# A change to a kernel

A Trainium2 kernel in raw Bass. Each change is traced through the code before it is run; then its result is given, and at the end why.

## The inputs

From the reference program:

~~~python
D_MODEL = 1024
BATCH = 1
SEQ = 256
DEPTH = 1
DEC_BATCH = 8
DEC_SEQ = 8
PAST_LEN = 2048
PAGE_SIZE = 128
D_CONF = D_MODEL
CONF_KERNEL = 31
D_SSM = D_MODEL
SSM_HEAD_DIM = 64
SSM_HEADS = D_SSM // SSM_HEAD_DIM
SSM_GROUPS = 2
SSM_HPG = SSM_HEADS // SSM_GROUPS
SSM_STATE = 128
SSM_CONV = 4
SSD_CHUNK = 128
XBC_DIM = D_SSM + 2 * SSM_GROUPS * SSM_STATE
D_MIX = D_CONF + D_SSM
IN_COLS = 2 * D_CONF + D_SSM + XBC_DIM + SSM_HEADS
MOE_GROUPS = 4
EXPERTS_PER_GROUP = 8
N_EXPERTS = MOE_GROUPS * EXPERTS_PER_GROUP
TOP_K_INNER = 2
D_EXPERT = D_MODEL // 2
EPS = 1e-6
kernel_name = 'hymba_conformer_ssd_hmoe_step'
~~~

The reference program's inputs, by name, type and shape:

~~~text
x_prompt: float32 [1, 256, 1024]
x_sample: float32 [8, 8, 1024]
state_conf_conv: float32 [1, 8, 30, 1024]
state_ssm_conv: float32 [1, 8, 3, 1536]
state_ssm: float32 [1, 8, 16, 64, 128]
ln_mix: float32 [1, 1024]
w_in: float32 [1, 1024, 4624]
conf_dw_w: float32 [1, 31, 1024]
conf_dw_b: float32 [1, 1024]
conf_ln_g: float32 [1, 1024]
conf_ln_b: float32 [1, 1024]
ssm_conv_w: float32 [1, 4, 1536]
ssm_conv_b: float32 [1, 1536]
ssm_dt_bias: float32 [1, 16]
ssm_a_log: float32 [1, 16]
ssm_d: float32 [1, 16]
ssm_norm_g: float32 [1, 1024]
w_out: float32 [1, 2048, 1024]
ln_ffn: float32 [1, 1024]
router_group_w: float32 [1, 1024, 4]
router_group_b: float32 [1, 4]
router_expert_w: float32 [1, 4, 1024, 8]
router_expert_b: float32 [1, 4, 8]
expert_w_gate: float32 [1, 32, 1024, 512]
expert_w_up: float32 [1, 32, 1024, 512]
expert_w_down: float32 [1, 32, 512, 1024]
ln_final: float32 [1024]
~~~

## The kernel

This version passes the check below. Parts that the changes do not touch are left out, as marked.

~~~python
from contextlib import ExitStack
import concourse.bass as bass
from concourse import mybir
ALU = mybir.AluOpType
ACT = mybir.ActivationFunctionType
AX = mybir.AxisListType
F32 = mybir.dt.float32
I32 = mybir.dt.int32
P = 128
D = 1024
KD = D // P
TP = 256
NB, TB = 8, 8
TS = NB * TB
T = TP + TS
TILES = [(0, 128), (128, 128), (256, 64)]
# ... lines 17 to 23 left out
XC_N = XBC // P
C_UA, C_UB, C_Z, C_X, C_DT = 0, D, 2 * D, 3 * D, 3 * D + XBC
# ... lines 26 to 30 left out
NE, EG, NG = 32, 8, 4
FE = 512
CAP = 64
MAXPASS = T // CAP
NC_POOL = 6
BIG = 8192.0
R = 6
UNIT = 4096
UNITS = ["ub0", "ua0", "ub1", "ua1", "x0", "x1", "x2", "z0", "z1", "o0", "o1", "o2", "o3"]
# ... lines 40 to 45 left out
EXPERT = expert_units()
# ... lines 47 to 50 left out
def bank_jobs():
    jobs = [(("xt", r, q), "dve") for r in range(3) for q in range(2)]
    for half in range(2):
        for c0 in (4 * half, 4 * half + 2):
# ... lines 55 to 84 left out
    jobs += [(("yos",), "dve"), (("yoT",), "dve")]
    for c in range(2):
        jobs += [(("sts", c, q), "dve") for q in range(2)]
    jobs += [((name,), "act") for name in ("rms4", "rms14", "rms", "rms1")]
    for c in range(2, NC):
        jobs += [(("sts", c, q), "dve") for q in range(2)]
    jobs += [(("out", 0, q), "dve") for q in range(2)] + [(("out", 1, 0), "dve")]
# ... lines 92 to 98 stand in the diff
N_CONV = J[("ac", 0)]
# ... lines 100 to 108 stand in the diff
    until.update({name: len(JOBS) for name in OUT_JOBS})
    until[("mean",)] = J[("seg", 0, 2)]
    banks, prev, last, held, own = [], [], {}, {}, {}
    b = -1
    for n, (name, _) in enumerate(JOBS):
        for wide in aside.get(n, []):
            k = 3 + OUT_JOBS.index(wide) if wide in OUT_JOBS else fixed.get(wide, (b + 1) % 8)
# ... lines 116 to 131 left out
def moe_jobs():
    tokens = lambda i: [("tokens", (i, h), "xgt", 2 * i + h + 1) for h in range(2)]
    down = lambda i: [("down", 2 * i + j, "yo", 2 * i + j + 1) for j in range(2)]
    jobs = tokens(0)
# ... lines 136 to 140 left out
MOE_JOBS = moe_jobs()
M = {(kind, at): n for n, (kind, at, _, _) in enumerate(MOE_JOBS)}
# ... lines 143 to 146 left out
def build(nc, A, O):
    hn_dram = nc.dram_tensor("hn_scratch", (T, D), F32).ap()
    with ExitStack() as ctx:
        def sb(name, shape, dt=F32):
            return ctx.enter_context(nc.sbuf_tensor(name, shape, dt))
        sems = {}
        def S(name):
            if name not in sems:
                sems[name] = ctx.enter_context(nc.semaphore("s_" + name))
            return sems[name]
        bank = [ctx.enter_context(nc.psum_tensor(f"bank{i}", [P, 512], F32)) for i in range(8)]
        ring = sb("ring", [P, R, UNIT])
        xv = sb("x_v_y", [P, 3 * D + 2 * NC * T])
# ... lines 160 to 170 left out
        zf, vf, xcf, yf = flat(zz), vy[:, 0:NC * T], xcx[:, 0:XC_N * T], vy[:, NC * T:]
        ident = sb("ident", [P, P])
        masks = sb("masks", [P, 5 * P])
        tri, later, before, ones = (masks[:, P * i:P * i + P] for i in range(4))
# ... lines 175 to 180 left out
        lnffn = sb("lnffn", [P, KD])
# ... lines 182 to 235 left out
        hn = vy[:, 0:3 * D].rearrange("p (r d) -> p r d", r=3)
        xgt = zf[:, 0:D].rearrange("p (k s) -> p k s", k=KD)
# ... lines 238 to 250 left out
        at = [UNIT]
        def moe(n):
            at[0] += n
            assert at[0] <= NC * U_W + KD * T
            return ra[:, at[0] - n:at[0]]
# ... lines 256 to 262 stand in the diff
        t32 = r3(moe(3 * NE))
# ... lines 264 to 270 stand in the diff
        slotno = moe(CAP)
        desc4, desc8, tokid, halfrow = moe(NG), moe(EG), moe(3), moe(1)
        cnt, wsl = moe(NE), moe(NE + 1)
        gidx = moe(NE + 2).bitcast(I32)
        gpair = moe(NE // 2).bitcast(I32)
        gtok = moe(NE + 1)
        pair_tok, pair_w = moe(NE // 2), moe(NE // 2)
        gcur = [moe(1).bitcast(I32) for _ in range(2)]
        mcount = moe(1).bitcast(I32)
        wait_word = moe(6)
        tokno = moe(T)
        back = [masks[:, T * b:T * b + T] for b in range(2)]
        gat = moe(D)
# ... lines 284 to 295 stand in the diff
            return slice(TILES[r][0], TILES[r][0] + TILES[r][1])
        def bc(ap, shape):
            return ap.to_broadcast(shape)
        def wait(eng, sem, value):
            if isinstance(value, int) and value <= 0:
                return
            eng.wait_ge(sem, value)
        def wait_apart(eng, sem, value):
            eng.wait_ge(S("ident"), 1)
            eng.wait_ge(sem, value)
        filled = S("filled")
        free = {"act": S("act_read"), "dve": S("dve_read")}
        def take(pe, *name):
            n = J[name]
            if PREV[n] is not None:
                pe.wait_ge(free[JOBS[PREV[n]][1]], RANK[PREV[n]] + 1)
            return bank[BANK[n]]
        def got(eng, *name):
            eng.wait_ge(filled, J[name] + 1)
            return bank[BANK[J[name]]]
# ... lines 316 to 318 left out
        def after_read(eng, *name):
            eng.wait_ge(*read_of(name))
        ring_in = [S(f"ring_in{s}") for s in range(R)]
        def landed(eng, unit):
            n = UNITS.index(unit)
            eng.wait_ge(ring_in[n % R], 16 * (n // R + 1))
            return ring[:, n % R, :]
        mix_slot = [ring[:, (N_MIX + m) % R, :] for m in range(R)]
        e_slot = [xcx[:, 0:UNIT], mix_slot[2], mix_slot[0], mix_slot[3], rb[:, 0:UNIT], mix_slot[1], mix_slot[4],
                  mix_slot[5], ra[:, 0:UNIT], vy[:, D:D + UNIT], xv[:, 0:UNIT]]
        n_slot = len(e_slot)
        expert_in = [S(f"expert_in{s}") for s in range(n_slot)]
        def expert_landed(eng, m, e):
# ... lines 332 to 337 stand in the diff
            return e_slot[j % n_slot]
        ctx.enter_context(nc.allow_non_contiguous_dma(reason="small parameters and state rows"))
        block = ctx.enter_context(nc.Block())
        w_in = A["w_in"][0].rearrange("(p k) c -> p k c", k=KD)
        w_out = A["w_out"][0].rearrange("(c p) n -> p c n", p=P)
        def expert_src(m, e):
            w = [A["expert_w_gate"], A["expert_w_up"], A["expert_w_down"]][m % 3]
            v = w[0, e] if isinstance(e, int) else w[0, bass.ds(e, 1)].rearrange("e a b -> (e a) b")
            return v.rearrange("(p k) f -> p (k f)", p=P)
        @block.sync
        def _(sp_):
            def load_x(r, sem):
                t0, n = TILES[r]
                src = A["x_prompt"][0, t0:t0 + n, :] if r < 2 else A["x_sample"].rearrange("b t d -> (b t) d")
                sp_.dma_start(xt[0:n, r, :], src).then_inc(sem, 16)
# ... lines 353 to 357 left out
            col = {"ub": C_UB, "ua": C_UA, "x": C_X, "z": C_Z}
            def slot_free(n):
                if n >= R:
                    old = UNITS[n - R]
                    if old == "o3":
                        sp_.wait_ge(filled, J[("outs",)] + 1)
                    elif old[0] == "o":
                        sp_.wait_ge(S("wo_used"), int(old[1]) + 1)
                    else:
                        sp_.wait_ge(filled, J[last[old]] + 1)
            def load_unit(n):
                kind, i = UNITS[n][:-1], int(UNITS[n][-1])
                if kind == "o":
                    dst, src = ring[:, n % R, :].rearrange("p (c n) -> p c n", c=4), w_out[:, 4 * i:4 * i + 4, :]
                else:
                    c0 = col[kind] + 512 * i
                    dst, src = ring[:, n % R, :].rearrange("p (k c) -> p k c", k=KD), w_in[:, :, c0:c0 + 512]
                sp_.dma_start(dst, src).then_inc(ring_in[n % R], 16)
            n_o0 = UNITS.index("o0")
            for n in range(n_o0 + 1):
                slot_free(n)
                load_unit(n)
                if n == 1:
                    ld = lambda dst, src: sp_.dma_start(dst, src).then_inc(S("par_in"), 16)
# ... lines 382 to 390 left out
            def load_expert(j):
                sp_.dma_start(e_slot[j % n_slot], expert_src(*EXPERT[j])).then_inc(expert_in[j % n_slot], 16)
# ... lines 393 to 398 left out
            sp_.wait_ge(filled, J[("seg", 1, 3)] + 1)
# ... lines 400 to 407 left out
            sp_.wait_ge(filled, J[("yos",)] + 1)
# ... lines 409 to 414 left out
            for c in range(NC):
# ... lines 416 to 423 left out
                if c == 4:
                    slot_free(N_MIX + 3)
                    load_expert(3)
            sp_.wait_ge(filled, J[("sts", NC - 1, 1)] + 1)
            load_x(2, S("x_again"))
            load_expert(4)
            sp_.wait_ge(S("h0_out1"), 64)
            load_expert(5)
# ... lines 432 to 448 stand in the diff
            sp_.wait_ge(S("gu_done"), 1)
            for j in (n_slot, n_slot + 1):
                load_half(j, 1, expert_in[j % n_slot])
            for j in range(n_slot + 2, len(EXPERT)):
                m, e = EXPERT[j - n_slot]
# ... lines 454 to 467 left out
            with sp_.If(over > CAP):
                sp_.wait_ge(S("dn_done"), NE)
                with sp_.Fori(0, MAXPASS - 1) as q:
                    with sp_.Fori(0, NE) as e:
                        sp_.wait_ge(S("sl_next"), q * NE + e + 1)
                        for m in range(3):
                            sp_.dma_start(ring[:, m, :], expert_src(m, e)).then_inc(S("sl_w"), 16)
# ... lines 475 to 485 left out
        def _(pool):
            own = [0]
            def link(ins):
                own[0] += 1
                ins.then_inc(S("pool_own"), 1)
                pool.wait_ge(S("pool_own"), own[0])
# ... lines 492 to 500 left out
            sel = lambda o, pat, op, fill, base, cm: pool.affine_select(
                out=o, in_=o, compare_op=op, fill=fill, base=base, pattern=pat, channel_multiplier=cm)
            sel(ident[:, :], [[-1, P]], ALU.not_equal, 1.0, 0, 1).then_inc(S("ident"), 1)
# ... lines 504 to 528 left out
            def tap(k):
# ... lines 530 to 536 left out
                pool.wait_ge(filled, J[("us", 1)] + 1)
                out = vv[:, :, TP:T].rearrange("p c (b t) -> p c b t", b=NB)
                pool.tensor_tensor(out, acc, tmp4, ALU.add).then_inc(S("conv_s"), 1)
# ... lines 540 to 549 left out
            pool.wait_ge(filled, J[("in", "x", 3)] + 1)
            link(pool.memset(cm, 0.0))
            pool.wait_ge(S("dta"), 1)
            pool.tensor_tensor(smask2, bc(laterb[:, :].unsqueeze(1), [P, H // G, TS]),
                               bc(dta2.unsqueeze(2), [P, H // G, TS]), ALU.mult).then_inc(S("smask2"), 1)
            pool.wait_ge(filled, J[("in", "x", 7)] + 1)
            for r in range(2):
                pool.tensor_tensor(smask[r], bc(later[:, :].unsqueeze(1), [P, H, P]),
                                   bc(dta[:, r, :].unsqueeze(2), [P, H, P]), ALU.mult).then_inc(S("smask"), 1)
# ... lines 559 to 574 left out
            for r in range(2):
                pool.wait_ge(S("dte"), r + 1)
                after_read(pool, "xT", r, 1)
                pool.tensor_tensor(xw[r].rearrange("p (h c) -> p h c", h=H),
                                   xdt[r].rearrange("p (h c) -> p h c", h=H),
                                   bc(dte[:, r, :].unsqueeze(2), [P, H, HD]), ALU.mult).then_inc(S("xw"), 1)
# ... lines 581 to 592 left out
            pool.dma_start(rbias[:, 0:NG], A["router_group_b"].to_broadcast([P, NG])).then_inc(S("wr_in"), 16)
# ... lines 594 to 596 left out
            pool.iota(slotno.rearrange("p (h j i) -> p h j i", h=2, i=2),
                      [[CAP // 2, 2], [1, CAP // 4], [CAP // 4, 2]], base=0,
                      channel_multiplier=0, allow_small_or_imprecise_dtypes=True)
            pool.iota(desc4, [[-1, NG]], base=NG, channel_multiplier=0, allow_small_or_imprecise_dtypes=True)
            pool.iota(desc8, [[-1, EG]], base=EG, channel_multiplier=0, allow_small_or_imprecise_dtypes=True)
            pool.iota(tokid, [[P, 3]], base=-int(BIG), channel_multiplier=1, allow_small_or_imprecise_dtypes=True)
            pool.iota(tokno, [[1, T]], base=0, channel_multiplier=0, allow_small_or_imprecise_dtypes=True)
# ... lines 604 to 623 stand in the diff
                pool.memset(gat[0:CAP, :], 0.0).then_inc(S("sl_next"), 1)
                with pool.Fori(0, MAXPASS - 1) as q:
                    pool.wait_ge(S("sl_idx"), q + 1)
# ... lines 627 to 639 left out
        def _(pe):
# ... lines 641 to 709 left out
            def total(name, quarters):
                after_read(pe, name + "4")
                pe.matmul(take(pe, name)[:, 0:T], ones[:, :], quarters, start=True, stop=True).then_inc(filled, 1)
# ... lines 713 to 865 left out
            for i in range(NB // 2):
                for b in STATE_ORDER[2 * i + 2:2 * i + 4]:
                    states_T(b)
                for g in range(G):
                    for j in range(2):
                        b = STATE_ORDER[2 * i + j]
                        after_read(pe, "h0T", b, g)
                        rows, c0 = TS * g + 32 * j, TS * b + 32 * j
# ... lines 874 to 954 left out
            logits(take(pe, "lg2"), 2).then_inc(filled, 1)
            def residual(r, halves=range(2)):
                n = TILES[r][1]
                pe.wait_ge(S("x2"), r + 1)
                for q in halves:
                    dst = acc[2 * r + q][:, :] if r < 2 else acc[4][TS * q:TS * q + TS, :]
# ... lines 961 to 967 stand in the diff
                k = TILES[r][1]
                return pe.matmul(pt[:, NE * to:NE * (to + n)].rearrange("p (a e) -> p a e", e=NE), m[0:k, :],
                                 bc(aa[0:k, r:r + 1, :], [k, n, NE]), **st)
            counts(ones, 0, 1, 3, start=True, stop=False)
            counts(before, 0, 0, start=False, stop=False)
            counts(before, 1, 1, start=False, stop=False)
# ... lines 974 to 988 stand in the diff
                        ins = pe.matmul(pt[CAP * h:CAP * h + CAP, 0:2 * NE], osel[0:n, w, r, :],
# ... lines 990 to 999 stand in the diff
                    ins = pe.transpose(to[:, P * k:P * k + P], gat[:, 4 * h + k:D:KD], ident[:, :])
                ins.then_inc(S("xg_T"), 1)
            def tokens_T_more():
                for k in range(KD):
                    ins = pe.transpose(b_t[:, CAP * k:CAP * k + CAP], gat[0:CAP, k:D:KD], ident[0:CAP, 0:CAP])
                return ins
            def carry_wait():
                pe.transpose(b_t[:, 0:P], ident[:, :], ident[:, :])
            def gate_up(to, x, wg, wu, first=False):
                for k in range(KD):
# ... lines 1010 to 1015 stand in the diff
                        ins.then_inc(S("gu_half"), 1)
                return ins
            def hidden_T(i):
# ... lines 1019 to 1033 left out
            def down_half(to, x, wd, q):
                for k in range(4):
                    for h in range(2):
                        c0 = D * k + 512 * q + 256 * h
# ... lines 1038 to 1054 left out
            def combine(i, part):
                if part == 0:
                    pe.wait_ge(S("places"), i + 1)
                    pe.wait_ge(S("yo"), 2 * i + 2)
# ... lines 1059 to 1068 stand in the diff
                        combine(i - 1, 0)
                    gate, up = expert_landed(pe, 0, e), expert_landed(pe, 1, e)
                    to = job_free(pe, "gate", e)
                    pe.wait_ge(S("xgt"), 2 * i + 2 if e else 1)
                    gate_up(to, xgt[:, :, own_half[e % 2]], gate, up, first=e == 0).then_inc(S("gu_done"), 1)
                more = i + 1 < NE // 2
# ... lines 1075 to 1081 stand in the diff
                    tokens_T(i + 1, 1)
                if i:
                    combine(i - 1, 2)
                if more:
# ... lines 1086 to 1090 left out
            down_half(job_free(pe, "down", NE - 1), hidt[:, :, own_half[1]], w_down, 0).then_inc(S("dn_half"), 1)
            pe.wait_ge(S("hidt"), NE // 2)
            down_half(job_bank("hidden", NE // 2 - 1), hidt[:, :, own_half[1]], w_down, 1).then_inc(S("dn_done"), 1)
            with pe.If(over > CAP):
# ... lines 1095 to 1101 stand in the diff
                        pe.wait_ge(S("sl_g"), 16 * (n + 1))
                        carry_wait()
                        tokens_T_more().then_inc(S("sl_xT"), 1)
                        pe.wait_ge(S("sl_x"), n + 1)
                        pe.wait_ge(S("sl_w"), 48 * (n + 1))
                        gate_up(b_gu, xgt_more, ring[:, 0, :], ring[:, 1, :]).then_inc(S("sl_gu"), 1)
# ... lines 1108 to 1112 left out
                        to_tokens(back[0][0:CAP, :], yo_more).then_inc(S("sl_back"), 1)
# ... lines 1114 to 1124 left out
        def _(act):
# ... lines 1126 to 1136 left out
            ld = lambda dst, src: act.dma_start(dst, src).then_inc(S("ssm_in"), 16)
# ... lines 1138 to 1143 left out
            def glu_parts(c0):
                for c in (c0, c0 + 1):
                    pt = got(act, "in", "b", c)
                    wait(act, S("glu"), c - 3)
                    act.activation(sig[c % 4], pt[:, 0:T], ACT.Sigmoid).then_inc(free["act"], 1)
                for c in (c0, c0 + 1):
                    pt = got(act, "in", "a", c)
                    wait(act, S("glu"), c - 1)
                    act.activation(uac[c % 2], pt[:, 0:T], ACT.Copy).then_inc(free["act"], 1)
            act.wait_ge(filled, J[("xt", 2, 1)] + 1)
# ... lines 1154 to 1157 left out
            act.activation(par[:, :, :], v[:, :, N_SPAR:], ACT.Copy).then_inc(S("par"), 1)
# ... lines 1159 to 1179 left out
            act.activation(dtr[:, T:T + TS], pt[0:H, TP:T], ACT.Copy).then_inc(free["act"], 1)
# ... lines 1181 to 1191 left out
            for c in range(XC_N):
                pt = got(act, "in", "x", c)
                act.activation(xb[:, c, SH:SH + TP], pt[:, 0:TP], ACT.Copy)
                act.activation(xs[:, c, :], pt[:, TP - SH:T], ACT.Copy).then_inc(free["act"], 1)
# ... lines 1196 to 1211 left out
            def scan_a(r):
                act.activation(dte[:, r, :], got(act, "ac", r)[:, 0:H], ACT.Exp).then_inc(free["act"], 1)
                after_read(act, "ac", r)
                act.sem_inc(S("dte"), 1)
# ... lines 1216 to 1218 left out
            def quarters(name, dst):
                act.activation(dst, got(act, name)[:, 0:T], ACT.Copy, scale=1.0 / 32).then_inc(free["act"], 1)
# ... lines 1221 to 1264 left out
            for q in range(2):
                act.activation(hp[:, 4 * q:4 * q + 4, :], c4(got(act, "st", 0, q)), ACT.Copy).then_inc(free["act"], 1)
# ... lines 1267 to 1275 left out
            for q in range(2):
                act.activation(hpt[:, 4 * q:4 * q + 4, :], c4(got(act, "hpT", q)), ACT.Copy).then_inc(free["act"], 1)
# ... lines 1278 to 1285 left out
            for c, b in enumerate(STATE_ORDER):
# ... lines 1287 to 1289 left out
                act.activation(h0t[c % 4][:, 0:512], pt[:, :], ACT.Copy).then_inc(free["act"], 1)
# ... lines 1291 to 1308 left out
            def normed(r):
                n = TILES[r][1]
                act.wait_ge(S("rinv"), r + 1)
                act.activation(hn[0:n, r, :], xt[0:n, r, :], ACT.Copy, scale=rst[0:n, 3 + r:4 + r])\
                    .then_inc(S("hn"), 1)
            for r, (t0, n) in enumerate(TILES):
                square2(r)
                normed(r)
                act.wait_ge(S("hn"), r + 1)
                act.dma_start(hn_dram[t0:t0 + n, :], hn[0:n, r, :]).then_inc(S("hn_out"), 16)
            act.wait_ge(S("g_in"), 1)
# ... lines 1320 to 1325 stand in the diff
                wait(act, S("hid"), e - 1)
                act.activation(sil[b], job_bank("gate", e)[0:CAP, :], ACT.Silu).then_inc(S("sil"), 1)
            def rows_back(e):
                act.wait_ge(S("dn_done"), e + 1)
                pt = job_bank("down", e)
# ... lines 1331 to 1334 left out
            for i in range(NE // 2):
# ... lines 1336 to 1338 left out
                wait(act, S("dn_done"), 2 * i)
# ... lines 1340 to 1345 left out
            with act.If(over > CAP):
                with act.Fori(0, MAXPASS - 1) as q:
                    with act.Fori(0, NE) as e:
                        n = q * NE + e
                        act.wait_ge(S("sl_gu"), n + 1)
                        act.activation(sil[0], b_gu[0:CAP, :], ACT.Silu).then_inc(S("sl_sil"), 1)
# ... lines 1352 to 1359 left out
            def part(to, of, rows):
# ... lines 1361 to 1382 left out
        def _(dve):
            own = [0]
            def link(ins):
                own[0] += 1
                ins.then_inc(S("dve_own"), 1)
                dve.wait_ge(S("dve_own"), own[0])
            tt_ = lambda out, a, b, op: dve.tensor_tensor(out, a, b, op)
            stt = lambda out, a, s_, b, op0, op1: dve.scalar_tensor_tensor(out=out, in0=a, scalar=s_, in1=b,
# ... lines 1391 to 1397 left out
            def x_gain(r):
                n = TILES[r][1]
                for q in range(2):
                    pt = got(dve, "xt", r, q)
                    v = pt[:, :].rearrange("p (k t) -> p k t", k=4)[:, :, 0:n]
                    tt_(ht[:, 4 * q:4 * q + 4, toks(r)], v,
                        bc(lnmix[:, 4 * q:4 * q + 4].unsqueeze(2), [P, 4, n]), ALU.mult).then_inc(free["dve"], 1)
# ... lines 1405 to 1411 left out
            def conv(src, dst, w, bias_row, taps, chunks, ready, sem, step, between=None):
                n = 0
                for c0 in range(0, chunks, 2):
# ... lines 1415 to 1417 left out
                    for k in range(taps):
                        for c in (c0, c0 + 1):
                            v, acc = src[:, c, k:k + TP], bank[6 + c % 2][:, 0:TP]
                            o = acc if k < taps - 1 else dst[:, c, 0:TP]
                            if k == 0:
                                wait(dve, sem, c - 1)
                                ins = dve.tensor_scalar(o, v, w[:, c, 0:1], w[:, c, bias_row:bias_row + 1],
                                                        ALU.mult, ALU.add)
                            else:
                                dve.wait_ge(step, n if k == taps - 1 and c > c0 else n - 1)
# ... lines 1428 to 1431 left out
                            else:
                                ins.then_inc(sem, 1)
            d48 = dtk[:, :, :].rearrange("p r h -> p (r h)")
            def softplus(c0):
                if c0 == 4:
# ... lines 1437 to 1440 left out
                    stt(sp[:, 0, :], d48, -1.0, d48, ALU.mult, ALU.max).then_inc(S("dt_abs"), 1)
# ... lines 1442 to 1471 left out
            dve.sem_inc(S("v_mean"), 1)
            c4 = lambda t: t[:, :].rearrange("p (c i) -> p c i", c=4)
            def scan_in(r):
                for q in range(2):
                    pt = got(dve, "xT", r, q)
                    tt_(xdt[r][:, 512 * q:512 * q + 512].rearrange("p (h c) -> p h c", h=8),
                        pt[:, :].rearrange("p (h c) -> p h c", h=8),
                        bc(dtk[:, r, 8 * q:8 * q + 8].unsqueeze(2), [P, 8, HD]), ALU.mult).then_inc(free["dve"], 1)
                pt = got(dve, "bc", r)
                dve.tensor_copy(bt[r], pt[:, 0:G * NS])
                tt_(cbm[r], pt[:, 256:512].rearrange("p (g i) -> p g i", g=G),
                    bc(tri[:, :].unsqueeze(1), [P, G, P]), ALU.mult).then_inc(free["dve"], 1)
# ... lines 1484 to 1498 left out
            tt_(vv[:, :, :], vv[:, :, :], bc(lnr.unsqueeze(1), [P, NC, T]), ALU.mult).then_inc(S("v_norm"), 1)
            h8 = lambda t: t.rearrange("p (h c) -> p h c", h=8)
            pt = got(dve, "xT2")
            tt_(h8(xdt2), h8(pt[:, :]), bc(dtk2.unsqueeze(2), [P, 8, HD]), ALU.mult).then_inc(free["dve"], 1)
# ... lines 1503 to 1507 left out
            tt_(seg2, seg2, bc(cbm2.unsqueeze(1), [P, 8, TS]), ALU.mult).then_inc(S("mdone"), 1)
            after_read(dve, "ac2")
            tt_(h8(xw2), h8(xdt2), bc(dte2.unsqueeze(2), [P, 8, HD]), ALU.mult).then_inc(S("xw2"), 1)
# ... lines 1511 to 1520 left out
            dve.sem_inc(S("hp_done"), 1)
# ... lines 1522 to 1525 left out
            for q in range(2):
                v = yt[:, 4 * q:4 * q + 4, toks(1)]
                tt_(v, v, c4(got(dve, "yd", 1, q)), ALU.add).then_inc(free["dve"], 1)
# ... lines 1529 to 1538 left out
            tt_(h8(yob), h8(pt[:, :]), bc(eat.unsqueeze(2), [P, 8, HD]), ALU.mult).then_inc(free["dve"], 1)
# ... lines 1540 to 1542 left out
            tt_(v, v, pt[:, :].rearrange("p (k g t) -> p g k t", k=4, g=G), ALU.add).then_inc(free["dve"], 1)
            after_read(dve, "yoT")
            def state_update(c):
# ... lines 1546 to 1553 left out
                dve.sem_inc(S("h0_new"), 1)
# ... lines 1555 to 1572 left out
            def out_add(r, halves):
                for q in halves:
                    pt = got(dve, "out", r, q)
                    v = xt[:, r, 512 * q:512 * q + 512]
                    tt_(v, v, pt[:, :], ALU.add).then_inc(free["dve"], 1)
                if q == 1:
                    after_read(dve, "out", r, 1)
                    dve.sem_inc(S("x2"), 1)
            def out_add_few():
# ... lines 1582 to 1587 left out
                dve.sem_inc(S("x2"), 1)
            def h2_gain(r):
                n = TILES[r][1]
                for q in range(2):
                    pt = got(dve, "h2", r, q)
                    v = pt[:, :].rearrange("p (k t) -> p k t", k=4)[:, :, 0:n]
                    tt_(h2t[:, 4 * q:4 * q + 4, toks(r)], v,
                        bc(lnffn[:, 4 * q:4 * q + 4].unsqueeze(2), [P, 4, n]), ALU.mult).then_inc(free["dve"], 1)
# ... lines 1596 to 1620 left out
            biased("lg2", [2])
            def col(n):
                return cols[:, n, :]
            def wide(n, w):
# ... lines 1625 to 1638 stand in the diff
            link(dve.tensor_reduce(le, t32.rearrange("p r (g e) -> p r e g", g=NG), AX.X, ALU.add))
# ... lines 1640 to 1654 stand in the diff
            tt_(first.rearrange("p u (j s) -> p u j s", j=2), bc(slotno.unsqueeze(1).unsqueeze(1), [P, 3, 2, CAP]),
                bc(first_at.unsqueeze(3), [P, 3, 2, CAP]), ALU.is_equal).then_inc(S("first"), 1)
# ... lines 1657 to 1682 stand in the diff
                dve.tensor_scalar(gidx[:, 0:NE], pt[:, 0:NE], BIG, None, ALU.add)
                dve.tensor_scalar(gtok[:, 0:NE], pt[:, 0:NE], BIG, None, ALU.add)
                return dve.tensor_copy(wsl[:, 0:NE], pt[:, NE:2 * NE])
            def pair_values(pt):
                for j in range(2):
                    rows = slice(CAP * j, CAP * j + CAP)
                    dve.tensor_scalar(pair_tok[rows, :], pt[rows, j:NE:2], BIG, None, ALU.add)
                    ins = dve.tensor_copy(pair_w[rows, :], pt[rows, NE + j:2 * NE:2])
                return ins
            def pair_indices(pt):
                for j in range(2):
                    rows = slice(CAP * j, CAP * j + CAP)
                    ins = dve.tensor_scalar(gpair[rows, 1:], pt[rows, 2 + j:NE:2], BIG, None, ALU.add)
                return ins
# ... lines 1697 to 1712 stand in the diff
                wait(dve, S("hid_T"), i)
                for e in (2 * i, 2 * i + 1):
                    dve.wait_ge(S("sil"), e + 1)
                    tt_(hid[e % 2], sil[e % 2], job_bank("gate", e)[CAP:P, :], ALU.mult).then_inc(S("hid"), 1)
# ... lines 1717 to 1720 left out
                wait(dve, S("added"), i - 1)
# ... lines 1722 to 1734 left out
            half_back(job_bank("down", NE - 1), 0).then_inc(S("yo_half"), 1)
            dve.wait_ge(S("dn_done"), NE)
            half_back(job_bank("hidden", NE // 2 - 1), 1).then_inc(S("yo"), 1)
            over = dve.value_load(mcount[0:1, 0:1], min_val=0, max_val=T)
            with dve.If(over > CAP):
                dve.wait_ge(S("added"), NE // 2 - 1)
                with dve.Fori(0, MAXPASS - 1) as q:
# ... lines 1742 to 1748 stand in the diff
                    with dve.Fori(0, NE) as e:
                        n = q * NE + e
                        dve.wait_ge(S("sl_xT"), n + 1)
                        tokens_more().then_inc(S("sl_x"), 1)
                        dve.wait_ge(S("sl_sil"), n + 1)
                        tt_(hid[0], sil[0], b_gu[CAP:P, :], ALU.mult).then_inc(S("sl_hid"), 1)
# ... lines 1755 to 1763 left out
            def scaled(dst, m, r, gain):
                stt(dst, acc[m][:, :], rst[:, 3 + r:4 + r], gain, ALU.mult, ALU.mult).then_inc(S("y_final"), 1)
# ... lines 1766 to 1785 left out
    arrays, ins, outs = {}, {}, {}
# ... lines 1787 to 1789 left out
        ins[name] = nc.dram_tensor(f"in_{name}", a.shape, mybir.dt.from_np(a.dtype), kind="ExternalInput").ap()
# ... lines 1791 to 1795 left out
~~~

## The check

Each version is built for the chip and then run in the instruction-level simulator with its race detector on. The run must end, and the outputs must be finite and agree with the reference within bounds. A version can fail by a data race, a semaphore race, a deadlock, NaN or inf, wrong values, a read of memory that it has not written, or a refusal by the build. The simulator fills memory that was never written with NaN and refuses most reads of bytes that still belong to an earlier tile.

## Change 1, to the kernel above

~~~diff
--- before.py
+++ after.py
@@ -92,7 +92,7 @@
     jobs += [(("h2", 0, q), "dve") for q in range(2)] + [(("out", 1, 1), "dve")]
     jobs += [(("h2", 1, q), "dve") for q in range(2)] + [(("outs",), "dve")]
     jobs += [(("lg",), "dve")] + [(("h2", 2, q), "dve") for q in range(2)]
-    jobs += [(("lg2",), "dve"), (("rank",), "dve"), (("first",), "dve"), (("slots",), "dve")]
+    jobs += [(("lg2",), "dve"), (("rank",), "dve"), (("sel", 0), "act"), (("sel", 1), "act"), (("slots",), "dve")]
     return jobs
 JOBS = bank_jobs()
 J = {name: n for n, (name, _) in enumerate(JOBS)}
@@ -100,9 +100,9 @@
 OUT_JOBS = [("out", r, q) for r in range(2) for q in range(2)] + [("outs",)]
 def bank_table():
     fixed = {("yos",): 2, ("mean",): 3, ("h2", 2, 0): 1, ("h2", 2, 1): 2, ("lg2",): 0, ("rank",): 1,
-             ("first",): 0, ("slots",): 2}
+             ("sel", 0): 0, ("sel", 1): 2, ("slots",): 2}
     aside = {J[("mean",)]: [("mean",)], J[("h0T", 0, 0)]: [("yos",)], J[("yoT",)]: OUT_JOBS, J[("h2", 0, 0)]: [("lg",)]}
-    for name in (("h2", 2, 0), ("h2", 2, 1), ("lg2",), ("rank",), ("first",), ("slots",)):
+    for name in (("h2", 2, 0), ("h2", 2, 1), ("lg2",), ("rank",), ("sel", 0), ("sel", 1), ("slots",)):
         aside[J[name]] = [name]
     until = {name: J[name] + 1 for name in fixed}
     until[("lg",)] = J[("lg",)] + 1
@@ -256,7 +256,7 @@
         r3 = lambda t: t.rearrange("p (r n) -> p r n", r=3)
         lg = r3(moe(3 * 36))
         ee = moe(2 * 3 * NE).rearrange("p (o u e) -> p o u e", o=2, u=3)
-        tee = moe(2 * 3 * NE).rearrange("p (o u e) -> p o u e", o=2, u=3)
+        tee = zf[:, D:D + 2 * 3 * NE].rearrange("p (o u e) -> p o u e", o=2, u=3)
         aa = r3(moe(3 * NE))
         og, sg4, t4 = (r3(moe(3 * NG)) for _ in range(3))
         le, o1, o2, s8, t8 = (r3(moe(3 * EG)) for _ in range(5))
@@ -264,7 +264,8 @@
         at[0] = UNIT + 1024
         cols = moe(3 * 16).rearrange("p (n r) -> p n r", r=3)
         val = moe(2 * 3 * 2 * NE).rearrange("p (o u c e) -> p o u c e", o=2, u=3, c=2)
-        osel = zf[:, 0:2 * 3 * CAP].rearrange("p (o u s) -> p o u s", o=2, u=3)
+        osel, osel_more = (zf[:, c0:c0 + 2 * 3 * CAP].rearrange("p (o u s) -> p o u s", o=2, u=3)
+                           for c0 in (D + 2 * 3 * NE, 0))
         first = zf[:, 2048:2048 + 3 * P].rearrange("p (u s) -> p u s", u=3)
         first_off, first_at = (zf[:, 2048 + 3 * P + 6 * b:2048 + 3 * P + 6 * b + 6].rearrange("p (u j) -> p u j", u=3)
                                for b in range(2))
@@ -284,12 +285,12 @@
         hid_pair = ra[:, UNIT + 512:UNIT + 1024]
         b_gu, b_t, b_dn = bank[0], bank[1], bank[2]
         def job_bank(kind, at):
-            return bank[M[kind, at] % 3]
+            return bank[(M[kind, at] + 1) % 3]
         def job_free(pe, kind, at):
             n = M[kind, at]
             if n >= 3:
                 pe.wait_ge(S(MOE_JOBS[n - 3][2]), MOE_JOBS[n - 3][3])
-            return bank[n % 3]
+            return bank[(n + 1) % 3]
         acc = bank[3:8]
         M_SSUM, M_G1, M_M1, M_M2, M_E, M_R, M_W1, M_W2, M_S1, M_S2, M_T, M_D = range(12)
         def toks(r):
@@ -332,6 +333,8 @@
             j = E_AT[m, e]
             if j == n_slot - 2:
                 eng.wait_ge(S("tenth_half"), 16)
+            if j == n_slot - 1:
+                eng.wait_ge(S("last_part"), 16)
             if j in (n_slot, n_slot + 1):
                 eng.wait_ge(S("first_halves"), 32)
             eng.wait_ge(expert_in[j % n_slot], 16 * (j // n_slot + 1))
@@ -432,17 +435,20 @@
             for m in range(4, R):
                 slot_free(N_MIX + m)
                 load_expert(m + 2)
+            def load_part(j, c0, c1, sem):
+                sp_.dma_start(e_slot[j % n_slot][:, c0:c1], expert_src(*EXPERT[j])[:, c0:c1]).then_inc(sem, 16)
+            def load_half(j, h, sem):
+                load_part(j, UNIT // 2 * h, UNIT // 2 * h + UNIT // 2, sem)
+            load_half(n_slot - 2, 1, S("tenth_half"))
             sp_.wait_ge(filled, J[("lg2",)] + 1)
             load_expert(n_slot - 3)
-            def load_half(j, h, sem):
-                part = slice(UNIT // 2 * h, UNIT // 2 * h + UNIT // 2)
-                sp_.dma_start(e_slot[j % n_slot][:, part], expert_src(*EXPERT[j])[:, part]).then_inc(sem, 16)
+            sp_.wait_ge(S("kept"), 1)
+            sp_.wait_ge(S("hn"), 3)
+            load_part(n_slot - 1, 0, 3 * D, S("last_part"))
             sp_.wait_ge(S("hn_out"), 48)
-            load_half(n_slot - 2, 0, S("tenth_half"))
-            sp_.wait_ge(S("gath_begun"), 1)
-            load_half(n_slot - 2, 1, expert_in[n_slot - 2])
-            sp_.wait_ge(S("kept"), 1)
-            load_expert(n_slot - 1)
+            sp_.wait_ge(filled, J[("sel", 1)] + 1)
+            load_half(n_slot - 2, 0, expert_in[n_slot - 2])
+            load_part(n_slot - 1, 3 * D, UNIT, expert_in[n_slot - 1])
             sp_.wait_ge(S("gu_half"), 1)
             for j in (n_slot, n_slot + 1):
                 load_half(j, 0, S("first_halves"))
@@ -604,20 +610,16 @@
             pool.memset(halfrow, 0.0)
             pool.memset(gidx, int(BIG)).then_inc(S("rconst"), 1)
             pool.wait_ge(filled, J[("outs",)] + 1)
-            link(pool.memset(gat, 0.0))
             pool.wait_ge(S("hn_out"), 48)
             pool.wait_ge(S("idx"), 1)
             def carry_wait(w):
                 pool.tensor_tensor(wait_word[:, w:w + 1], halfrow, halfrow, ALU.add)
-            for i in range(NE // 2):
-                wait(pool, S("xg_T"), 2 * i)
+            for i in range(1, NE // 2):
+                pool.wait_ge(S("xg_T"), 2 * i)
                 pool.indirect_dma_start(gat, None, hn_dram[:, :],
                                         bass.IndirectOffsetOnAxis(ap=gpair[:, i:i + 1], axis=0),
                                         bounds_check=T - 1, oob_is_err=False).then_inc(S("gath"), 16)
-                if i == 0:
-                    pool.memset(wait_word[:, 0:1], 0.0).then_inc(S("gath_begun"), 1)
-                    pool.wait_ge(S("idx"), 2)
-            pool.wait_ge(S("gath"), 16 * (NE // 2))
+            pool.wait_ge(S("gath"), 16 * (NE // 2 - 1))
             over = pool.value_load(mcount[0:1, 0:1], min_val=0, max_val=T)
             with pool.If(over > CAP):
                 pool.wait_ge(S("xg_T"), NE)
@@ -961,7 +963,8 @@
                     ins = pe.matmul(dst, ident[0:n, 0:n], xt[0:n, r, 512 * q:512 * q + 512], start=True, stop=False)
                 return ins
             residual(0)
-            residual(1, [0])
+            residual(1)
+            residual(2).then_inc(S("kept"), 1)
             pe.wait_ge(S("chosen"), 1)
             pt = take(pe, "rank")
             def counts(m, r, to, n=1, **st):
@@ -974,15 +977,16 @@
             counts(ones, 1, 2, 2, start=False, stop=False)
             counts(before, 2, 2, start=False, stop=False)
             counts(ones, 2, 3, start=False, stop=True).then_inc(filled, 1)
-            residual(2)
+            pe.wait_ge(S("hn"), 3)
             pe.wait_ge(S("first"), 1)
-            pt = take(pe, "first")
-            for r in range(3):
-                n = TILES[r][1]
-                ins = pe.matmul(pt[:, 0:1], first[0:n, r, :], tokid[0:n, r:r + 1], start=r == 0, stop=r == 2)
-            ins.then_inc(filled, 1)
-            residual(1, [1]).then_inc(S("kept"), 1)
-            def slot_values(pt):
+            for h in range(2):
+                pt = take(pe, "sel", h)
+                for r in range(3):
+                    n = TILES[r][1]
+                    ins = pe.matmul(pt[:, :], first[0:n, r, :], hn[0:n, r, 512 * h:512 * h + 512],
+                                    start=r == 0, stop=r == 2)
+                ins.then_inc(filled, 1)
+            def slot_values(pt, osel):
                 for n_, (r, w) in enumerate([(r, w) for r in range(3) for w in range(2)]):
                     n = TILES[r][1]
                     for h in range(2):
@@ -990,10 +994,6 @@
                                         val[0:n, w, r, :, :].rearrange("p c e -> p (c e)"),
                                         start=n_ == 0, stop=n_ == 5)
                 return ins
-            pe.wait_ge(S("osel"), 1)
-            slot_values(take(pe, "slots")).then_inc(filled, 1)
-            after_read(pe, "first")
-            pe.wait_ge(free["act"], len([1 for _, who in JOBS if who == "act"]))
             def tokens_T(i, h):
                 to = job_free(pe, "tokens", (i, h))
                 for k in range(4):
@@ -1010,6 +1010,8 @@
                     st = dict(start=k == 0, stop=k == KD - 1)
                     if first and k == 4:
                         pe.wait_ge(S("xgt"), 2)
+                        pe.wait_ge(S("osel"), 1)
+                        slot_values(take(pe, "slots"), osel).then_inc(filled, 1)
                     pe.matmul(to[0:CAP, :], x[:, k, :], wg[:, FE * k:FE * k + FE], **st)
                     ins = pe.matmul(to[CAP:P, :], x[:, k, :], wu[:, FE * k:FE * k + FE], **st)
                     if first and k == 3:
@@ -1059,10 +1061,10 @@
                 ins = to_tokens(back[i % 2], yo_of, (PARTS[:3], PARTS[3:5], PARTS[5:])[part])
                 if part == 2:
                     ins.then_inc(S("added"), 1)
-            pe.wait_ge(S("gath"), 16)
+            after_read(pe, "rank")
+            after_read(pe, "sel", 1)
             for h in range(2):
                 tokens_T(0, h)
-            after_read(pe, "slots")
             for i in range(NE // 2):
                 for e in (2 * i, 2 * i + 1):
                     if i and e % 2:
@@ -1075,7 +1077,9 @@
                 if i:
                     combine(i - 1, 1)
                 if more:
-                    pe.wait_ge(S("gath"), 16 * (i + 2))
+                    if i == 0:
+                        after_read(pe, "slots")
+                    pe.wait_ge(S("gath"), 16 * (i + 1))
                     tokens_T(i + 1, 0)
                 hidden_T(i)
                 if more:
@@ -1095,7 +1099,7 @@
                 pe.wait_ge(S("yo"), NE)
                 with pe.Fori(0, MAXPASS - 1) as q:
                     pe.wait_ge(S("sl_osel"), q + 1)
-                    slot_values(b_gu).then_inc(S("sl_slots"), 1)
+                    slot_values(b_gu, osel_more).then_inc(S("sl_slots"), 1)
                     wait_apart(pe, S("sl_idx"), q + 1)
                     with pe.Fori(0, NE) as e:
                         n = q * NE + e
@@ -1320,6 +1324,8 @@
             act.activation(sg4[:, :, :], sg4[:, :, :], ACT.Exp).then_inc(S("g_exp"), 1)
             act.wait_ge(S("e_in"), 1)
             act.activation(cols[:, M_E, :], cols[:, M_D, :], ACT.Exp).then_inc(S("e_exp"), 1)
+            for h in range(2):
+                act.activation(gat[:, 512 * h:512 * h + 512], got(act, "sel", h)[:, :], ACT.Copy).then_inc(free["act"], 1)
             def silu(e):
                 b = e % 2
                 act.wait_ge(S("gu_done"), e + 1)
@@ -1625,14 +1631,12 @@
                 return bc(cols[:, n, :].unsqueeze(2), [P, 3, w])
             def first_max(vals, w, mx, out, desc, tmp_):
                 link(dve.tensor_reduce(col(mx), vals, AX.X, ALU.max))
-                for r in range(3):
-                    ins = stt(tmp_[:, r, :], vals[:, r, :], col(mx)[:, r:r + 1], desc, ALU.is_equal, ALU.mult)
-                link(ins)
+                link(tt_(tmp_, vals, wide(mx, w), ALU.is_equal))
+                link(tt_(tmp_, tmp_, bc(desc.unsqueeze(1), [P, 3, w]), ALU.mult))
                 link(dve.tensor_reduce(col(M_T), tmp_, AX.X, ALU.max))
                 link(tt_(out, tmp_, wide(M_T, w), ALU.is_equal))
             groups = lg[:, :, 0:NG]
             first_max(groups, NG, M_SSUM, og, desc4, t4)
-            tt_(sg4, groups, wide(M_SSUM, NG), ALU.subtract).then_inc(S("g_in"), 1)
             by_group = lambda t: t.rearrange("p r (g e) -> p r g e", g=NG)
             of_group = bc(og.unsqueeze(3), [P, 3, NG, EG])
             link(tt_(by_group(t32), by_group(lg[:, :, NG:]), of_group, ALU.mult))
@@ -1640,15 +1644,17 @@
             first_max(le, EG, M_M1, o1, desc8, s8)
             link(stt(le, o1, -3.0e38, le, ALU.mult, ALU.add))
             first_max(le, EG, M_M2, o2, desc8, s8)
-            tt_(col(M_D), col(M_M2), col(M_M1), ALU.subtract).then_inc(S("e_in"), 1)
             in_group = lambda t: bc(t.unsqueeze(2), [P, 3, NG, EG])
             link(tt_(s8, o1, o2, ALU.add))
             tt_(by_group(aa), in_group(s8), of_group, ALU.mult).then_inc(S("chosen"), 1)
+            tt_(sg4, groups, wide(M_SSUM, NG), ALU.subtract).then_inc(S("g_in"), 1)
+            tt_(col(M_D), col(M_M2), col(M_M1), ALU.subtract).then_inc(S("e_in"), 1)
             for w, oo in enumerate((o1, o2)):
                 ins = tt_(by_group(ee[:, w]), in_group(oo), of_group, ALU.mult)
             link(ins)
+            dve.wait_ge(S("chosen"), 1)
+            dve.tensor_scalar(first_off, aa[:, :, 0:2], -BIG, BIG, ALU.mult, ALU.add).then_inc(S("first_off"), 1)
             places_of = cols[:, M_S1:M_S2 + 1, :]
-            dve.tensor_scalar(first_off, aa[:, :, 0:2], -BIG, BIG, ALU.mult, ALU.add).then_inc(S("first_off"), 1)
             pt = got(dve, "rank")
             dve.wait_ge(S("first_off"), 1)
             link(tt_(first_at, r3(pt[:, 0:3 * NE])[:, :, 0:2], first_off, ALU.add))
@@ -1657,26 +1663,29 @@
             dve.tensor_copy(cnt, pt[:, 3 * NE:4 * NE])
             tt_(tee, ee, bc(r3(pt[:, 0:3 * NE]).unsqueeze(1), [P, 2, 3, NE]), ALU.mult).then_inc(free["dve"], 1)
             tt_(val[:, :, :, 0, :], ee, bc(tokid.unsqueeze(1).unsqueeze(3), [P, 2, 3, NE]), ALU.mult)
+            after_read(dve, "rank")
+            link(dve.tensor_reduce(places_of, tee, AX.X, ALU.add))
+            def slot_select(osel):
+                return tt_(osel.rearrange("p o u s -> p (o u) s"), bc(slotno.unsqueeze(1), [P, 6, CAP]),
+                           bc(places_of.rearrange("p n r -> p (n r)").unsqueeze(2), [P, 6, CAP]), ALU.is_equal)
+            slot_select(osel)
             dve.wait_ge(S("g_exp"), 1)
             link(dve.tensor_reduce(col(M_G1), sg4, AX.X, ALU.add))
-            pt = got(dve, "first")
-            dve.tensor_scalar(gpair[:, 0:1], pt[:, 0:1], BIG, None, ALU.add).then_inc(S("idx"), 1)
             link(dve.reciprocal(col(M_G1), col(M_G1)))
             dve.wait_ge(S("e_exp"), 1)
             link(dve.tensor_scalar(col(M_R), col(M_E), 1.0, None, ALU.add))
             link(dve.reciprocal(col(M_R), col(M_R)))
             link(tt_(col(M_W1), col(M_G1), col(M_R), ALU.mult))
             link(tt_(col(M_W2), col(M_W1), col(M_E), ALU.mult))
-            tt_(val[:, :, :, 1, :], ee, bc(cols[:, M_W1:M_W2 + 1, :].unsqueeze(3), [P, 2, 3, NE]), ALU.mult)
-            after_read(dve, "rank")
-            link(dve.tensor_reduce(places_of, tee, AX.X, ALU.add))
-            def slot_select():
-                return tt_(osel.rearrange("p o u s -> p (o u) s"), bc(slotno.unsqueeze(1), [P, 6, CAP]),
-                           bc(places_of.rearrange("p n r -> p (n r)").unsqueeze(2), [P, 6, CAP]), ALU.is_equal)
-            slot_select().then_inc(S("osel"), 1)
-            dve.wait_ge(S("idx"), 1)
-            dve.sem_inc(free["dve"], 1)
-            after_read(dve, "first")
+            tt_(val[:, :, :, 1, :], ee, bc(cols[:, M_W1:M_W2 + 1, :].unsqueeze(3), [P, 2, 3, NE]), ALU.mult)\
+                .then_inc(S("osel"), 1)
+            def tokens(i, h):
+                dve.wait_ge(S("xg_T"), 2 * i + h + 1)
+                src = job_bank("tokens", (i, h))
+                tt_(xgt[:, 4 * h:4 * h + 4, :], src[:, :].rearrange("p (k s) -> p k s", k=4),
+                    bc(lnffn[:, 4 * h:4 * h + 4].unsqueeze(2), [P, 4, P]), ALU.mult).then_inc(S("xgt"), 1)
+            for h in range(2):
+                tokens(0, h)
             link(dve.tensor_reduce(cols[:, M_T, 0:1], cnt, AX.X, ALU.max))
             dve.tensor_copy(mcount, cols[:, M_T, 0:1]).then_inc(S("count_ready"), 1)
             def slot_indices(pt):
@@ -1697,16 +1706,9 @@
             pair_indices(got(dve, "slots")).then_inc(S("idx"), 1)
             slot_indices(got(dve, "slots"))
             pair_values(got(dve, "slots")).then_inc(free["dve"], 1)
-            def tokens(i, h):
-                dve.wait_ge(S("xg_T"), 2 * i + h + 1)
-                src = job_bank("tokens", (i, h))
-                tt_(xgt[:, 4 * h:4 * h + 4, :], src[:, :].rearrange("p (k s) -> p k s", k=4),
-                    bc(lnffn[:, 4 * h:4 * h + 4].unsqueeze(2), [P, 4, P]), ALU.mult).then_inc(S("xgt"), 1)
             def tokens_more():
                 return tt_(xgt_more, b_t[:, :].rearrange("p (k s) -> p k s", k=KD),
                            bc(lnffn[:, :].unsqueeze(2), [P, KD, CAP]), ALU.mult)
-            for h in range(2):
-                tokens(0, h)
             def places(b, tok, w):
                 return dve.tensor_scalar(back[b], tokno, tok, w, ALU.is_equal, ALU.mult)
             for i in range(NE // 2):
@@ -1742,7 +1744,7 @@
                     dve.wait_ge(S("sl_next"), q * NE + 1)
                     dve.tensor_scalar(places_of, places_of, -float(CAP), None, ALU.add).then_inc(S("sl_own"), 1)
                     dve.wait_ge(S("sl_own"), q + 1)
-                    slot_select().then_inc(S("sl_osel"), 1)
+                    slot_select(osel_more).then_inc(S("sl_osel"), 1)
                     dve.wait_ge(S("sl_slots"), q + 1)
                     slot_indices(b_gu).then_inc(S("sl_idx"), 1)
                     wait_apart(dve, S("sl_idx"), q + 1)
~~~

### Trace

1. Hunks in order.
- Jobs and banks: `first` becomes `sel 0` (bank 0) and `sel 1` (bank 2), both read by "act"; `slots` stays in bank 2.
- SBUF: `tee` goes to zf[1024:1216], `osel` to zf[1216:1600], and `osel_more` keeps zf[0:384].
- MoE banks rotate by (n+1)%3. `expert_landed` gains `last_part`.
- sync: slots 9 and 10 load in parts, with new waits.
- pool: the `gat` memset, gather 0 and `gath_begun` go.
- tensor: residuals move up, `sel` matmuls read `hn`, `slots` sits inside the first `gate_up`, and the waits change.
- scalar: copies `sel` into `gat`.
- vector: `first_max`, the `g_in`/`e_in` order, `slot_select`, `tokens(0,h)` and the `free` increments change.
- Overflow: uses `osel_more`.

2. Does `filled` keep job order? The tensor queue issues rank, sel 0, sel 1, and `slots` inside expert 0's `gate_up`, which matches the list. `free["dve"]` comes once from rank (the `tee` line) and once from slots (`pair_values`). The `sem_inc` that belonged to `first` is gone with that job. `free["act"]` gains one increment per `sel` copy. The counts agree.

3. Banks before the loop. `sel 0` takes bank 0 after lg2, and `sel 1` takes bank 2 after h2(2,1), each through `take`. Token job n=0 goes to bank 1, where rank was; `after_read(pe, "rank")` covers it. Job n=1 goes to bank 2 after `after_read(pe, "sel", 1)`. Gate 0 is n=2, bank 0; sel 0 was read earlier on the same scalar FIFO, so the sel 1 count covers it.

4. Could `slots` hit tokens(0,1) in bank 2? At k == 4 the tensor queue runs `pe.wait_ge(S("xgt"), 2)`, which the vector read of bank 2 increments. `slots` starts only then, while gate 0 accumulates in bank 0, so the Trainium skill's per-bank clearing of `has_written` cannot touch gate 0's sums. Gate 1 is n=3, bank 1, freed at xgt 1. Tokens (1,0) is the next job, bank 2: `if i == 0: after_read(pe, "slots")` stands in front. Later jobs use distance 3, unchanged by a constant shift. The bank-table body is left out; `until` = J+1 frees bank 2 exactly at `slots`, as printed.

5. Is there a cycle? Vector signals `chosen`, `g_in`, `e_in`, then waits for rank. Tensor makes rank after `residual(2)`, which needs x2 = 3, and that precedes lg2. Tensor then waits for `hn` 3 and `first`. Scalar raises `hn` before its `g_in` wait, then does the two exps, then sel. Vector raises `first`, then needs `g_exp` and `e_exp`, both reachable without sel. It raises `osel` before waiting for xg_T 1 and 2. Tensor transposes need rank's read and sel's copies, not `osel`. Gate 0 starts with xgt 1, and k == 4 asks for xgt 2 and `osel`. Vector waits for `slots` only after both tokens calls. No cycle remains.

6. Who fills `gat` without the memset? The matmul contracts `first[0:n, r, :]` (128 columns, j then s) with `hn[0:n, r, 512*h : 512*h+512]`, so row 64j+s gets that slot's token or zero. Two copies cover all 1024 columns and 128 rows, thus nothing is unwritten. `start=r == 0, stop=r == 2` closes three tiles. Later skipped out-of-range rows keep finite old rows, whose token numbers match nothing in `places`. The output is 512 fp32 columns, one bank.

7. Gather counts. i=1 waits xg_T 2, after both transposes of `gat`, and ends at gath 16. Tensor at loop i=0 waits 16*(0+1)=16. At i=7 it waits 128, which gathers 1 to 8 supply, and tokens 8 follow. The last is i=14, 240; pool also ends on 16*15=240. `idx` is now raised once, by `pair_indices`, before pool's wait at 1; column 0 of `gpair` has no reader.

8. `hn` and `xt` overwritten too soon? Slot 10 is xv[0:4096]; 3*D splits it, consistent with `xt` below and `hn` tile 0 above. The low part waits `kept` (all residual reads, matmuls complete in order) and `hn` 3 (all scalar reads of `xt`). Slot 9's low half and slot 10's top wait `hn_out` 48 and `filled` for sel 1, the two readers of `hn`. Semaphores: slot 9 gets 16 on `tenth_half` and 16 on expert_in[9]; slot 10 gets 16 on `last_part` and 16 on expert_in[10]. Each has one DMA per semaphore round, so no shared count.

9. Slot 9's high half now loads earlier. It is vy[3072:5120], outside `hn` and inside the y buffer starting at NC*T=2560. The preceding `slot_free` loop ends at m=5; its "o3" branch waits `filled` for `outs`, after which the projection has read y. N_MIX's value is left out, yet the o3 branch exists for this ring position. Where `square2` puts its elementwise result is also left out; no printed line puts it there.

10. zf overlaps: z ends before `tee`, `osel` and `first` are written. `tee` [1024,1216), `osel` [1216,1600) and `first` from 2048 are disjoint from each other and from `xgt` [0,1024). Tokens therefore cannot destroy `osel` before `slots`. MoE-loop buffers that might share those columns follow `gu_done` 1, which comes after the `slots` matmuls in tensor order.
In overflow, `osel_more` falls on `xgt`. Vector has passed `dn_done` NE, so the readers are gone.

11. The shorter `moe` run: without `tee` the printed temporaries total 108+192+96+36+120+96=648 columns below the reset at UNIT+1024. `ee` is last read by the `val` line that raises `osel`, ahead of `sil` and `hid` writes.

12. Vector details. `first_max` makes an equality, links, multiplies by `desc`, links, same result as the fused form. `sg4` reads M_SSUM, which later calls do not write. `first_off` follows `dve.wait_ge(S("chosen"), 1)`. The `tee` reduction follows `after_read(dve, "rank")`. `slot_select` reads `places_of` after its link. `osel` rides on a later instruction with several linked waits between, on a strict FIFO engine. Broadcast shapes [P,3,w] and [P,6,CAP] agree.

13. Residual 1's second half moves ahead of rank. Bank 6 was out(1,1); `x2` 2 is raised after that read, and bank 7's `outs` is read before `x2` 3. No order is lost.

14. No fault follows from printed lines. The riskiest new access is `slots` entering bank 2 mid-gate, closed by the xgt 2 wait and by `after_read(pe, "slots")`. The early load of slot 9's upper half is next, resting on the `outs` wait. The forecast is a pass, with some doubt left to omitted buffer definitions.

Verdict before the run: it passes the check (chance of passing: 77 in 100).

### Result

The version passed the check.

## Why change 1 passed

A near version failed with a data race:

~~~text
RaceCondition: Single-core race (core 0)
WRITE(x_v_y) without proper synchronization with prior op READ(x_v_y) which is Activation instruction #181, but this WRITE is only synchronized with Activation instructions through #180. The current op is SDMA packets on HWDGE queue of SP (qSPDynamicHW) engines 0,1,2,3,4,5,6,7,8,9,10,11,12,13,14,15 (#56 on engine 0).
Prior Instruction I-3836 : ACT Activation wait:S[s_rinv]>=2 out=[dt.float32@x_v_y_set+4096:[[8192, 128], [1, 1024]]] in=[dt.float32@x_v_y_set+1024:[[8192, 128], [1, 1024]], 0, dt.float32@rst_set+4:[[8, 128], [1, 1]], 0] func=ActivationFunctionType.Copy  update:S[s_hn]++1
[cut]
~~~

From that version to this one:

~~~diff
--- before.py
+++ after.py
@@ -334,4 +334,6 @@
             if j == n_slot - 2:
                 eng.wait_ge(S("tenth_half"), 16)
+            if j == n_slot - 1:
+                eng.wait_ge(S("last_part"), 16)
             if j in (n_slot, n_slot + 1):
                 eng.wait_ge(S("first_halves"), 32)
@@ -434,15 +436,18 @@
                 slot_free(N_MIX + m)
                 load_expert(m + 2)
+            def load_part(j, c0, c1, sem):
+                sp_.dma_start(e_slot[j % n_slot][:, c0:c1], expert_src(*EXPERT[j])[:, c0:c1]).then_inc(sem, 16)
             def load_half(j, h, sem):
-                part = slice(UNIT // 2 * h, UNIT // 2 * h + UNIT // 2)
-                sp_.dma_start(e_slot[j % n_slot][:, part], expert_src(*EXPERT[j])[:, part]).then_inc(sem, 16)
+                load_part(j, UNIT // 2 * h, UNIT // 2 * h + UNIT // 2, sem)
             load_half(n_slot - 2, 1, S("tenth_half"))
             sp_.wait_ge(filled, J[("lg2",)] + 1)
             load_expert(n_slot - 3)
             sp_.wait_ge(S("kept"), 1)
-            load_expert(n_slot - 1)
+            sp_.wait_ge(S("hn"), 3)
+            load_part(n_slot - 1, 0, 3 * D, S("last_part"))
             sp_.wait_ge(S("hn_out"), 48)
             sp_.wait_ge(filled, J[("sel", 1)] + 1)
             load_half(n_slot - 2, 0, expert_in[n_slot - 2])
+            load_part(n_slot - 1, 3 * D, UNIT, expert_in[n_slot - 1])
             sp_.wait_ge(S("gu_half"), 1)
             for j in (n_slot, n_slot + 1):
~~~

The near version broke at the reload of slot 10, `xv[:, 0:UNIT]`, which covers `xt` in columns 0 to 3071 and `hn` tile 0 in 3072 to 4095.

`kept` is raised by the tensor queue after `residual(2)`. It orders the tensor engine's reads of `xt`, and does not cover the scalar copies of tiles 1 and 2 in `normed`.

In the near version `load_expert(n_slot - 1)` followed the `lg2` count and `kept`, with no wait on `hn` or `hn_out`. The message names the pair: an SP DMA write against a scalar read at offset 1024, tile 1 of `xt`, in I-3836, which waits `s_rinv` >= 2 and updates `s_hn`.

This version puts `sp_.wait_ge(S("hn"), 3)` before `load_part(n_slot - 1, 0, 3 * D, S("last_part"))`, so the three `normed` copies have completed. Columns 3072 to 4095 follow `hn_out` 48 and the `sel` 1 count, after the DMA and matmul reads of `hn`. The near version lacked that order too; the message does not name it, so a second race there is only likely.

In the kernel before the change, `hn_out` 48 stood ahead of `load_expert(n_slot - 1)` and covered both the scalar reads of `xt` and the stores of `hn`; `kept` covered the tensor reads of `xt`.

The rule comes from the code and the message: a semaphore orders only the accesses behind its increments.

On a chip. No chip run of this version is shown, and a pass in the simulator leaves that open.

The trace in hindsight. Step 8 decided it: it splits slot 10 at 3*D and gives each part the waits for its own readers, `kept` with `hn` 3, then `hn_out` 48 with `sel` 1. Recounted: gather waits of 128 and 240, y from column 2560, slot 9's upper half at 3072 to 5119, 648 temporary columns. Steps 3 and 4 rest on a MoE job order partly left out; step 9 on N_MIX and `square2`; step 10 on when z ends. The pass settles those doubts for the simulated run only. Step 14 ranks the `slots` bank and slot 9 as riskiest, though the near failure lay in slot 10, which step 8 had closed.

To carry over. When a buffer reload is moved ahead of an older wait, list each engine and DMA that still reads or writes each column range of the target, and find a wait that proves that access's completion; a semaphore from one engine does not cover another engine's reads that it had not waited for.
